# A change to a kernel

A Trainium2 kernel in Tile. Each change is traced through the code before it is run; then its result is given, and at the end why.

## The reference

~~~python
import math
import jax, jax.numpy as jnp
from jax import lax
import numpy as np
D_MODEL = 1024
BATCH = 1
SEQ = 4096
DEPTH = 1
D_HYENA = 768
D_LRU = 768
D_MIX = D_HYENA + D_LRU
N_HYENA_GROUPS = 12
N_LRU_HEADS = 12
LRU_HEAD_DIM = D_LRU // N_LRU_HEADS
D_IN = 4 * D_HYENA + 2 * D_LRU
HYENA_SHORT_CONV = 3
LRU_CONV = 4
FILTER_EMB_DIM = 33
FILTER_BANDS = (FILTER_EMB_DIM - 1) // 2
FILTER_HIDDEN = 64
FILTER_TARGET = 1e-2
FAST_DECAY_PCT = 0.3
SLOW_DECAY_PCT = 1.5
MIN_DECAY = math.log(FILTER_TARGET) / FAST_DECAY_PCT
MAX_DECAY = math.log(FILTER_TARGET) / SLOW_DECAY_PCT
LRU_C = 8.0
EPS = 1e-6
kernel_name = "hymba_hyena_rglru_bidir_block"
def _rmsnorm(x, g):
    xf = x.astype(jnp.float32)
    y = xf * lax.rsqrt(jnp.mean(xf * xf, axis=-1, keepdims=True) + EPS)
    return (y * g.astype(jnp.float32)).astype(x.dtype)
def _dwconv(u, w, b, pad_lo, pad_hi):
    L = u.shape[1]
    up = jnp.pad(u, ((0, 0), (pad_lo, pad_hi), (0, 0)))
    y = b
    for k in range(w.shape[0]):
        y = y + up[:, k:k + L, :] * w[k]
    return y
def _hyena_filter(L, w1, b1, f1, w2, b2, f2, w3, b3, f3, w4):
    f32 = jnp.float32
    t = jnp.linspace(0.0, 1.0, L, dtype=f32)[:, None]
    w = (2.0 * math.pi / L) * jnp.arange(L, dtype=f32)[:, None]
    f = jnp.linspace(1e-4, FILTER_BANDS - 1, FILTER_BANDS, dtype=f32)[None, :]
    z = jnp.concatenate([t, jnp.cos(w * f), -jnp.sin(w * f)], axis=-1)
    h = jnp.sin(f1.astype(f32) * (z @ w1.astype(f32) + b1.astype(f32)))
    h = jnp.sin(f2.astype(f32) * (h @ w2.astype(f32) + b2.astype(f32)))
    h = jnp.sin(f3.astype(f32) * (h @ w3.astype(f32) + b3.astype(f32)))
    h = h @ w4.astype(f32)
    deltas = jnp.linspace(MIN_DECAY, MAX_DECAY, D_HYENA, dtype=f32)
    window = jnp.exp(-t * jnp.abs(deltas)[None, :])
    h_fwd = h[:, :D_HYENA] * window
    h_bwd = h[:, D_HYENA:] * window
    k = jnp.concatenate([h_fwd, jnp.zeros((1, D_HYENA), f32), h_bwd[:0:-1]], axis=0)
    return k / (jnp.sum(jnp.abs(k), axis=0, keepdims=True) + EPS)
def _fft_conv(u, k):
    L = u.shape[1]
    U = jnp.fft.rfft(u, n=2 * L, axis=1)
    K = jnp.fft.rfft(k, n=2 * L, axis=0)
    return jnp.fft.irfft(U * K[None], n=2 * L, axis=1)[:, :L]
def _lin_comb(c1, c2):
    a1, b1 = c1
    a2, b2 = c2
    return a1 * a2, a2 * b1 + b2
def _rglru_dir(xb, wa, ba, wx, bx, lam):
    B, L, _ = xb.shape
    xh = xb.reshape(B, L, N_LRU_HEADS, LRU_HEAD_DIM)
    r = jax.nn.sigmoid(jnp.einsum('blhi,hij->blhj', xh, wa).reshape(B, L, D_LRU) + ba)
    i = jax.nn.sigmoid(jnp.einsum('blhi,hij->blhj', xh, wx).reshape(B, L, D_LRU) + bx)
    log_a = -LRU_C * r * jax.nn.softplus(-lam)
    a = jnp.exp(log_a)
    mult = jnp.sqrt(-jnp.expm1(2.0 * log_a))
    mult = mult.at[:, 0].set(1.0)
    _, h = lax.associative_scan(_lin_comb, (a, mult * (i * xb)), axis=1)
    return h
def setup_inputs(seed: int = 0) -> dict:
    key = jax.random.key(seed)
    ks = iter(jax.random.split(key, 40))
    f32 = jnp.float32
    def nrm(shape, scale):
        return jax.random.normal(next(ks), shape, f32) * scale
    x = jax.random.normal(next(ks), (BATCH, SEQ, D_MODEL), f32)
    a_c = jax.random.uniform(next(ks), (DEPTH, 2, D_LRU), f32, 0.9, 0.999)
    a_base = a_c ** (1.0 / LRU_C)
    lru_lam = jnp.log(a_base) - jnp.log1p(-a_base)
    return {
        "x": x,
        "norm_g": 1.0 + nrm((DEPTH, D_MODEL), 0.02),
        "w_in": nrm((DEPTH, D_MODEL, D_IN), D_MODEL ** -0.5),
        "hy_conv_w": nrm((DEPTH, HYENA_SHORT_CONV, 3 * D_HYENA), HYENA_SHORT_CONV ** -0.5),
        "hy_conv_b": nrm((DEPTH, 3 * D_HYENA), 0.02),
        "flt_w1": nrm((DEPTH, FILTER_EMB_DIM, FILTER_HIDDEN), FILTER_EMB_DIM ** -0.5),
        "flt_b1": nrm((DEPTH, FILTER_HIDDEN), 0.02),
        "flt_f1": 1.0 + nrm((DEPTH, FILTER_HIDDEN), 0.02),
        "flt_w2": nrm((DEPTH, FILTER_HIDDEN, FILTER_HIDDEN), FILTER_HIDDEN ** -0.5),
        "flt_b2": nrm((DEPTH, FILTER_HIDDEN), 0.02),
        "flt_f2": 1.0 + nrm((DEPTH, FILTER_HIDDEN), 0.02),
        "flt_w3": nrm((DEPTH, FILTER_HIDDEN, FILTER_HIDDEN), FILTER_HIDDEN ** -0.5),
        "flt_b3": nrm((DEPTH, FILTER_HIDDEN), 0.02),
        "flt_f3": 1.0 + nrm((DEPTH, FILTER_HIDDEN), 0.02),
        "flt_w4": nrm((DEPTH, FILTER_HIDDEN, 2 * D_HYENA), FILTER_HIDDEN ** -0.5),
        "hy_skip": nrm((DEPTH, D_HYENA), 0.5),
        "lru_conv_w": nrm((DEPTH, LRU_CONV, D_LRU), LRU_CONV ** -0.5),
        "lru_conv_b": nrm((DEPTH, D_LRU), 0.02),
        "lru_wa": nrm((DEPTH, 2, N_LRU_HEADS, LRU_HEAD_DIM, LRU_HEAD_DIM), LRU_HEAD_DIM ** -0.5),
        "lru_ba": nrm((DEPTH, 2, D_LRU), 0.02),
        "lru_wx": nrm((DEPTH, 2, N_LRU_HEADS, LRU_HEAD_DIM, LRU_HEAD_DIM), LRU_HEAD_DIM ** -0.5),
        "lru_bx": nrm((DEPTH, 2, D_LRU), 0.02),
        "lru_lam": lru_lam,
        "hy_out_g": 1.0 + nrm((DEPTH, D_HYENA), 0.02),
        "lru_out_g": 1.0 + nrm((DEPTH, D_LRU), 0.02),
        "w_out": nrm((DEPTH, D_MIX, D_MODEL), D_MIX ** -0.5),
        "final_g": 1.0 + nrm((D_MODEL,), 0.02),
    }
def reference(x, norm_g, w_in, hy_conv_w, hy_conv_b, flt_w1, flt_b1, flt_f1,
              flt_w2, flt_b2, flt_f2, flt_w3, flt_b3, flt_f3, flt_w4, hy_skip,
              lru_conv_w, lru_conv_b, lru_wa, lru_ba, lru_wx, lru_bx, lru_lam,
              hy_out_g, lru_out_g, w_out, final_g):
    f32 = jnp.float32
    L = x.shape[1]
    for l in range(DEPTH):
        xn = _rmsnorm(x, norm_g[l])
        proj = jnp.einsum('bld,de->ble', xn, w_in[l]).astype(f32)
        o = 0
        hy_in = proj[..., o:o + 3 * D_HYENA]; o += 3 * D_HYENA
        hy_gate = proj[..., o:o + D_HYENA]; o += D_HYENA
        lru_in = proj[..., o:o + D_LRU]; o += D_LRU
        lru_gate = proj[..., o:o + D_LRU]
        hy = _dwconv(hy_in, hy_conv_w[l].astype(f32), hy_conv_b[l].astype(f32), 1, 1)
        v = hy[..., :D_HYENA]
        x0 = hy[..., D_HYENA:2 * D_HYENA]
        x1 = hy[..., 2 * D_HYENA:]
        kfilt = _hyena_filter(L, flt_w1[l], flt_b1[l], flt_f1[l], flt_w2[l], flt_b2[l],
                              flt_f2[l], flt_w3[l], flt_b3[l], flt_f3[l], flt_w4[l])
        u = v * x1
        y_hy = x0 * (_fft_conv(u, kfilt) + hy_skip[l].astype(f32) * u)
        xb = _dwconv(lru_in, lru_conv_w[l].astype(f32), lru_conv_b[l].astype(f32), 1, 2)
        h_f = _rglru_dir(xb, lru_wa[l, 0].astype(f32), lru_ba[l, 0].astype(f32),
                         lru_wx[l, 0].astype(f32), lru_bx[l, 0].astype(f32),
                         lru_lam[l, 0].astype(f32))
        h_b = _rglru_dir(xb[:, ::-1], lru_wa[l, 1].astype(f32), lru_ba[l, 1].astype(f32),
                         lru_wx[l, 1].astype(f32), lru_bx[l, 1].astype(f32),
                         lru_lam[l, 1].astype(f32))[:, ::-1]
        y_lru = h_f + h_b
        y_cat = jnp.concatenate([
            _rmsnorm(y_hy, hy_out_g[l]) * jax.nn.silu(hy_gate),
            _rmsnorm(y_lru, lru_out_g[l]) * jax.nn.silu(lru_gate)], axis=-1)
        y = jnp.einsum('ble,ed->bld', y_cat.astype(x.dtype), w_out[l])
        x = x + y.astype(x.dtype)
    return _rmsnorm(x, final_g)
_drawn_inputs = setup_inputs
def setup_inputs(seed=0):
    import zlib
    import numpy as np
    out = dict(_drawn_inputs(seed))
    spreads = {}
    factors = {'norm_g': 3.19,
     'hy_conv_b': 4.44,
     'flt_b1': 8.0,
     'flt_f1': 8.0,
     'flt_b2': 8.0,
     'flt_f2': 8.0,
     'flt_b3': 8.0,
     'flt_f3': 64.0,
     'lru_ba': 25.488,
     'lru_bx': 23.331,
     'hy_out_g': 35.928,
     'lru_out_g': 33.237,
     'final_g': 7.85}
    for name, (base, spread) in spreads.items():
        noise = np.random.default_rng([zlib.crc32(name.encode()), seed]).standard_normal(out[name].shape)
        drawn = base * np.exp(spread * noise) if base else spread * noise
        out[name] = __import__('jax').numpy.asarray(drawn.astype(out[name].dtype))
    for name, factor in factors.items():
        out[name] = (out[name] * factor).astype(out[name].dtype)
    return out
~~~

## The kernel

This version passes the check below.

~~~python
import itertools
import math
from contextlib import ExitStack
import numpy as np
import concourse.bass as bass
import concourse.tile as tile
from concourse import mybir
from concourse.masks import make_identity
from concourse._compat import with_exitstack
F32 = mybir.dt.float32
F32R = mybir.dt.float32r
AF = mybir.ActivationFunctionType
ALU = mybir.AluOpType
PSUM = bass.MemoryType.PSUM
DRAM = bass.MemoryType.DRAM
P = 128
L = 4096
D = 1024
C = 768
CB = C // P
KT = D // P
TC = 512
NCH = L // TC
NX = 12
S3 = 0.85
AHEAD = 3
EPS = 1e-6
TWO_PI = 2.0 * math.pi
CW1 = 6.28125
CW2 = float(np.float32(np.floor((TWO_PI - CW1) * 2.0 ** 22) / 2.0 ** 22))
CW3 = float(np.float32(TWO_PI - CW1 - CW2))
MAGIC = 1.5 * 2.0 ** 23
PI_LO = 3.1415925
def shape_constants():
    f = np.float32
    t = np.linspace(0.0, 1.0, L, dtype=f)
    w = f(2.0 * math.pi / L) * np.arange(L, dtype=f)
    bands = np.linspace(1e-4, 15, 16, dtype=f)
    ang = (w[:, None] * bands[None, :]).astype(f).astype(np.float64)
    z = np.concatenate([t[:, None], np.cos(ang), -np.sin(ang)], 1).astype(f)
    zf = np.zeros((P, L), f)
    zf[:33] = z.T
    zf[64:97, 1:] = z[:0:-1].T
    tn = np.zeros((P, 64), f)
    tn[:64] = -t.reshape(64, 64)
    trev = np.ones(L, f)
    trev[1:] = t[:0:-1]
    tn[64:] = -trev.reshape(64, 64)
    lo, hi = math.log(1e-2) / 0.3, math.log(1e-2) / 1.5
    absd = np.abs(np.linspace(lo, hi, C, dtype=f))[None, :]
    pp = np.arange(128)[:, None].astype(np.float64)
    k1 = np.arange(64)[None, :].astype(np.float64)
    fa = np.zeros((128, 128))
    fa[:, :64] = np.cos(TWO_PI * pp * k1 / 128)
    fa[:, 64:] = -np.sin(TWO_PI * pp * k1 / 128)
    fa[:, 64] = np.cos(math.pi * pp[:, 0])
    j = np.arange(64)
    tb = np.zeros((128, 65, 128))
    ib = np.zeros((128, 65, 128))
    for k in range(65):
        th = TWO_PI * ((j[:, None] * (k + 128 * j[None, :])) % 8192) / 8192
        c, s = np.cos(th), np.sin(th)
        if k == 0 or k == 64:
            r = 0 if k == 0 else 64
            tb[r:r + 64, k, :64] = c
            tb[r:r + 64, k, 64:] = -s
        else:
            tb[:64, k, :64] = c
            tb[:64, k, 64:] = -s
            tb[64:, k, :64] = s
            tb[64:, k, 64:] = c
        wre = np.concatenate([c.T, s.T], 1)
        wim = np.concatenate([-s.T, c.T], 1)
        if k == 0:
            wre[:, 64:] = 0
            wim[:, 64:] = 0
        if k == 64:
            wre = np.concatenate([np.zeros((64, 64)), c.T], 1)
            wim = np.concatenate([np.zeros((64, 64)), -s.T], 1)
        ib[:64, k], ib[64:, k] = wre, wim
    p64 = np.arange(64)[None, :].astype(np.float64)
    kk = np.arange(64)[:, None].astype(np.float64)
    fi = np.zeros((128, 64))
    fi[:64] = 2 * np.cos(TWO_PI * kk * p64 / 128) / 8192
    fi[0] = 1.0 / 8192
    fi[64:] = -2 * np.sin(TWO_PI * kk * p64 / 128) / 8192
    fi[64] = np.cos(math.pi * p64[0]) / 8192
    return dict(c_zf=zf, c_tn=tn, c_absd=absd.astype(f), c_fa=fa.astype(f), c_tb=tb.astype(f),
                c_ib=ib.astype(f), c_fi=fi.astype(f))
@with_exitstack
def tile_hymba_block(ctx: ExitStack, tc: tile.TileContext, a: dict, out: bass.AP, dbg=None):
    nc = tc.nc
    dram = ctx.enter_context(tc.tile_pool(name="dram", bufs=1, space=DRAM))
    cst = ctx.enter_context(tc.tile_pool(name="cst", bufs=1))
    xs = [[dram.tile([P, 2, TC], F32, name=f"xs{n}_{kt}") for kt in range(KT)] for n in range(NCH)]
    xb_d = [dram.tile([P, L], F32, name=f"xbd{b}") for b in range(CB)]
    ut_d = dram.tile([L, C], F32, name="utd")
    x0_d = [dram.tile([P, L], F32, name=f"x0d{b}") for b in range(CB)]
    y_d = [[dram.tile([P, L], F32, name=f"yd{r}_{b}") for b in range(CB)] for r in range(2)]
    yf_d = [dram.tile([P, L], F32, name=f"yfd{b}") for b in range(CB)]
    s_d = [dram.tile([2, CB, P, TC], F32, name=f"sd{n}") for n in range(NCH)]
    ef_d = dram.tile([2, 64, 64, C], F32, name="efd")
    eu_d = dram.tile([2, 64, 64, C], F32, name="eud")
    ey_d = dram.tile([2, 64, 64, C], F32, name="eyd")
    ident = cst.tile([P, P], F32, name="ident")
    make_identity(nc, ident)
    ones = cst.tile([P, 1], F32, name="ones")
    nc.vector.memset(ones, 1.0)
    epsb = cst.tile([P, 1], F32, name="epsb")
    nc.vector.memset(epsb, EPS)
    rn = cst.tile([P, CB], F32, name="rn")
    main = ctx.enter_context(tc.tile_pool(name="main", bufs=1))
    psctx = ExitStack()
    pcfg = dict(pool=psctx.enter_context(tc.tile_pool(name="psa", bufs=1, space=PSUM)), mm=2, aux=2)
    right = ExitStack()
    xpool = right.enter_context(tc.tile_pool(name="xpool", bufs=1, side="right"))
    NW = 10
    def mm_ps():
        return pcfg["pool"].tile([P, TC], F32, name="mm", bufs=pcfg["mm"])
    def aux_ps():
        return pcfg["pool"].tile([P, 2, 512], F32, name="aux", bufs=pcfg["aux"])
    blocks = lambda ap: ap.rearrange("(b c) -> b c", c=P)
    rows2 = lambda ap: ap.rearrange("d (b c) -> (d b) c", c=P)
    groups = [
        [("ng", blocks(a["norm_g"][0]), 8), ("lcw", rows2(a["lru_conv_w"][0]), 24), ("lcb", blocks(a["lru_conv_b"][0]), 6),
         ("hcw", rows2(a["hy_conv_w"][0]), 54), ("hcb", blocks(a["hy_conv_b"][0]), 18)],
        [("ba", rows2(a["lru_ba"][0]), 12), ("bx", rows2(a["lru_bx"][0]), 12), ("lam", rows2(a["lru_lam"][0]), 12),
         ("hog", blocks(a["hy_out_g"][0]), 6), ("log", blocks(a["lru_out_g"][0]), 6)]
        + [(n, a["flt_" + n], 1) for n in ("b1", "f1", "b2", "f2", "b3", "f3")],
    ]
    par = {}
    def load_params(gi, eng):
        rows = cst.tile([P, P], F32, name="rows", bufs=2)
        nc.vector.memset(rows, 0.0)
        cols = cst.tile([P, P], F32, name=f"cols{gi}")
        r0 = 0
        for name, src, n in groups[gi]:
            w = src.shape[-1]
            for q in range(0, P, w):
                eng.dma_start(rows[r0:r0 + n, q:q + w], src)
            par[name] = (cols, r0)
            r0 += n
        ps = aux_ps()[:, 0, 0:P]
        nc.tensor.transpose(ps, rows, ident)
        nc.vector.tensor_copy(cols, ps)
    def prm(name, i):
        t, c0 = par[name]
        return t[:, c0 + i:c0 + i + 1]
    half_b = cst.tile([P, 24], F32, name="half_b")
    sp4 = cst.tile([P, 12], F32, name="sp4")
    nsp4 = cst.tile([P, 12], F32, name="nsp4")
    fb = cst.tile([P, 3], F32, name="fb")
    def derived_params():
        nc.vector.tensor_scalar(half_b, par["ba"][0][:, 0:24], 0.5, None, op0=ALU.mult)
        for li in range(3):
            nc.vector.tensor_tensor(fb[:, li:li + 1], prm(f"b{li + 1}", 0), prm(f"f{li + 1}", 0), ALU.mult)
        t = lambda n: cst.tile([P, 12], F32, name="sp_" + n)
        lam = par["lam"][0][:, par["lam"][1]:par["lam"][1] + 12]
        e = t("e")
        nc.scalar.activation(e, lam, AF.Abs)
        nc.scalar.activation(e, e, AF.Exp, scale=-1.0)
        s = t("s")
        nc.vector.tensor_scalar(s, e, 2.0, None, op0=ALU.add)
        nc.vector.reciprocal(s, s)
        nc.vector.tensor_tensor(s, e, s, ALU.mult)
        s2 = t("s2")
        nc.vector.tensor_tensor(s2, s, s, ALU.mult)
        acc = t("acc")
        nc.vector.memset(acc, 1.0 / 17)
        for k in range(15, 0, -2):
            nc.vector.tensor_tensor(acc, acc, s2, ALU.mult)
            nc.vector.tensor_scalar(acc, acc, 1.0 / k, None, op0=ALU.add)
        nc.vector.tensor_tensor(acc, acc, s, ALU.mult)
        nc.vector.tensor_scalar(e, lam, -1.0, 0.0, op0=ALU.mult, op1=ALU.max)
        nc.vector.scalar_tensor_tensor(acc, acc, 2.0, e, op0=ALU.mult, op1=ALU.add)
        nc.vector.tensor_scalar(sp4, acc, 4.0, None, op0=ALU.mult)
        nc.vector.tensor_scalar(nsp4, acc, -4.0, None, op0=ALU.mult)
    halo = cst.tile([P, 24, 3], F32, name="halo")
    nc.gpsimd.memset(halo, 0.0)
    def phase_x():
        tiles = []
        with tc.tile_pool(name="xp", bufs=1, side="right") as xp:
            for n in range(NCH):
                xt = [xp.tile([P, D], F32, name="xt", bufs=4) for _ in range(4)]
                ss = xp.tile([P, 4], F32, name="ss", bufs=2)
                for q in range(4):
                    t0 = n * TC + q * P
                    nc.sync.dma_start(xt[q], a["x"][0, t0:t0 + P, :])
                    sq = xp.tile([P, D], mybir.dt.bfloat16, name="sq", bufs=1)
                    nc.scalar.activation(sq, xt[q], AF.Square, accum_out=ss[:, q:q + 1])
                rt = xp.tile([P, 4], F32, name="rt", bufs=2)
                nc.scalar.activation(rt, ss, AF.Sqrt, bias=epsb, scale=1.0 / D)
                nc.vector.reciprocal(rt, rt)
                for q in range(4):
                    nc.vector.tensor_scalar(xt[q], xt[q], rt[:, q:q + 1], None, op0=ALU.mult)
                chunk = []
                for kt in range(KT):
                    ps = pcfg["pool"].tile([P, TC], F32, name="xt", bufs=1)
                    for q in range(4):
                        nc.tensor.transpose(ps[:, q * P:(q + 1) * P], xt[q][:, kt * P:(kt + 1) * P], ident)
                    g = prm("ng", kt)
                    x = xpool.tile([P, 2, TC], F32R, name="x", bufs=NX)
                    nc.scalar.activation(x[:, 0], ps, AF.Copy, scale=g)
                    nc.vector.scalar_tensor_tensor(x[:, 1], ps, g, x[:, 0].bitcast(F32), op0=ALU.mult, op1=ALU.subtract)
                    nc.sync.dma_start(xs[n][kt], x.bitcast(F32))
                    chunk.append(x)
                yield n, chunk
    def load_x(n):
        chunk = []
        for kt in range(KT):
            x = xpool.tile([P, 2, TC], F32R, name="x", bufs=NX)
            nc.sync.dma_start(x.bitcast(F32), xs[n][kt])
            chunk.append(x)
        return chunk
    def load_w(e):
        stg = xpool.tile([P, KT, P], F32, name="s4", bufs=2)
        nc.sync.dma_start(stg, a["w_in"][0][:, e * P:(e + 1) * P].rearrange("(k p) e -> p k e", p=P))
        w = main.tile([P, 2, KT, P], F32R, name="w", bufs=NW)
        nc.vector.tensor_copy(w[:, 0], stg)
        nc.vector.tensor_tensor(w[:, 1], stg, w[:, 0].bitcast(F32), ALU.subtract)
        return w
    def inproj(es, chunks=None):
        get = lambda n: load_x(n) if chunks is None else next(chunks)[1]
        nxt = get(0)
        wt = {e: load_w(e) for e in es}
        for n in range(NCH):
            x = nxt
            for i, e in enumerate(es):
                if i == AHEAD and n + 1 < NCH:
                    nxt = get(n + 1)
                w = wt[e]
                ps = mm_ps()
                for kt in range(KT):
                    nc.tensor.matmul(ps, lhsT=w[:, 0, kt, :], rhs=x[kt][:, 0], start=kt == 0, stop=False)
                    nc.tensor.matmul(ps, lhsT=w[:, 0, kt, :], rhs=x[kt][:, 1], start=False, stop=False)
                    nc.tensor.matmul(ps, lhsT=w[:, 1, kt, :], rhs=x[kt][:, 0], start=False, stop=kt == KT - 1)
                consume(n, e, ps)
                yield
        if chunks is not None:
            for _ in chunks:
                pass
    def conv(n, hi, ps, w, b):
        K = len(w)
        last = n == NCH - 1
        R = xpool.tile([P, TC + 8], F32, name="raw", bufs=2)
        nc.gpsimd.tensor_copy(R[:, 0:K - 1], halo[:, hi, 0:K - 1])
        nc.scalar.activation(R[:, K - 1:K - 1 + TC], ps, AF.Copy)
        if last:
            nc.gpsimd.memset(R[:, K - 1 + TC:TC + 2 * K - 3], 0.0)
        else:
            nc.gpsimd.tensor_copy(halo[:, hi, 0:K - 1], R[:, TC:TC + K - 1])
        skip = K - 2 if n == 0 else 0
        N = TC + (K - 2 if last else 0)
        y = xpool.tile([P, TC + 8], F32, name="cv", bufs=3)
        nc.scalar.activation(y[:, :N], R[:, 0:N], AF.Identity, scale=w[0], bias=b)
        for k in range(1, K):
            nc.vector.scalar_tensor_tensor(y[:, :N], R[:, k:k + N], w[k], y[:, :N], op0=ALU.mult, op1=ALU.add)
        return y, skip, N, n * TC - (K - 2)
    def store_conv(res, dst):
        y, skip, N, t0 = res
        nc.sync.dma_start(dst[:, t0 + skip:t0 + N], y[:, skip:N])
    hold = {}
    def store_u(b, res):
        y, skip, N, t0 = res
        dst = ut_d[:, b * P:(b + 1) * P]
        ps = pcfg["pool"].tile([P, 4, P], F32, name="tp", bufs=1)
        for q in range(4):
            nc.tensor.transpose(ps[:, q, :], y[:, q * P:(q + 1) * P], ident)
        th = xpool.tile([P, 4, P], F32, name="ut", bufs=2)
        nc.scalar.activation(th, ps, AF.Copy)
        if skip:
            nc.sync.dma_start(dst[0:P - 1], th[1:, 0, :])
            nc.sync.dma_start(dst[P - 1:4 * P - 1].rearrange("(q t) c -> t q c", t=P), th[:, 1:, :])
        else:
            nc.sync.dma_start(dst[t0:t0 + TC].rearrange("(q t) c -> t q c", t=P), th)
        if N > TC:
            ps = pcfg["pool"].tile([P, 4, P], F32, name="tp", bufs=1)
            nc.tensor.transpose(ps[0:1, 0, :], y[:, TC:TC + 1], ident)
            th = xpool.tile([P, 4, P], F32, name="ut", bufs=2)
            nc.scalar.activation(th[0:1, 0], ps[0:1, 0], AF.Copy)
            nc.sync.dma_start(dst[L - 1:L], th[0:1, 0])
    def consume(n, e, ps):
        if 24 <= e < 30:
            i = e - 24
            store_conv(conv(n, 18 + i, ps, [prm("lcw", 6 * k + i) for k in range(4)], prm("lcb", i)), xb_d[i])
        elif e < 18:
            r = conv(n, e, ps, [prm("hcw", 18 * k + e) for k in range(3)], prm("hcb", e))
            if e < 6:
                hold[e] = r
            elif e < 12:
                store_conv(r, x0_d[e - 6])
            else:
                y, N = r[0], r[2]
                nc.vector.tensor_tensor(y[:, :N], y[:, :N], hold.pop(e - 12)[0][:, :N], ALU.mult)
                store_u(e - 12, r)
        else:
            g = xpool.tile([P, TC + 8], F32, name="cv", bufs=3)
            nc.scalar.activation(g[:, :TC], ps, AF.Silu)
            r, i = (0, e - 18) if e < 24 else (1, e - 30)
            nc.sync.dma_start(s_d[n][r, i], g[:, :TC])
    def phase_lru():
        T = 1024
        NT = L // T
        with tc.tile_pool(name="lru", bufs=1) as lp:
            for b in range(CB):
                wg = lp.tile([P, 4, P], F32, name="wg")
                nc.gpsimd.memset(wg, 0.0)
                for d in range(2):
                    for gi, nm in enumerate(("lru_wa", "lru_wx")):
                        for hh in range(2):
                            nc.sync.dma_start(wg[64 * hh:64 * hh + 64, 2 * d + gi, 64 * hh:64 * hh + 64],
                                              a[nm][0, d, 2 * b + hh])
                for d in range(2):
                    c = d * CB + b
                    col = lambda t: t[:, c:c + 1]
                    order = list(range(NT)) if d == 0 else list(range(NT - 1, -1, -1))
                    prev = None
                    for pair in (order[0:2], order[2:4]):
                        part = []
                        for n in pair:
                            sl = slice(n * T, (n + 1) * T)
                            xb = lp.tile([P, T], F32, name="xb", bufs=2)
                            nc.sync.dma_start(xb, xb_d[b][:, sl])
                            aa = lp.tile([P, T], F32, name="aa", bufs=3)
                            bb = lp.tile([P, T], F32, name="bb", bufs=3)
                            th = lp.tile([P, T], F32, name="th", bufs=2)
                            m2 = lp.tile([P, T], F32, name="m2", bufs=2)
                            for gi, t in enumerate((th, bb)):
                                ps = aux_ps()
                                for h in range(2):
                                    nc.tensor.matmul(ps[:, h], lhsT=wg[:, 2 * d + gi, :], rhs=xb[:, h * 512:(h + 1) * 512],
                                                     start=True, stop=True)
                                nc.scalar.activation(t, ps.rearrange("p h t -> p (h t)"), AF.Tanh, scale=0.5,
                                                     bias=half_b[:, 12 * gi + c:12 * gi + c + 1])
                            nc.scalar.activation(aa, th, AF.Exp, scale=col(nsp4), bias=col(nsp4))
                            nc.scalar.activation(th, th, AF.Tanh, scale=col(sp4), bias=col(sp4))
                            nc.vector.tensor_tensor(m2, aa, aa, ALU.mult)
                            nc.vector.scalar_tensor_tensor(m2, m2, 1.0, th, op0=ALU.add, op1=ALU.mult)
                            nc.vector.scalar_tensor_tensor(bb, bb, 1.0, xb, op0=ALU.add, op1=ALU.mult)
                            part.append((n, sl, aa, bb, m2))
                            yield
                        for _, _, _, _, m2 in part:
                            nc.scalar.activation(m2, m2, AF.Sqrt, scale=0.25)
                        for n, sl, aa, bb, m2 in part:
                            if n == order[0]:
                                f = 0 if d == 0 else T - 1
                                nc.vector.memset(m2[:, f:f + 1], 0.5)
                            nc.vector.tensor_tensor(bb, bb, m2, ALU.mult)
                            if d == 0:
                                ini = 0.0 if prev is None else prev[:, T - 1:T]
                                nc.vector.tensor_tensor_scan(bb, aa, bb, ini, op0=ALU.mult, op1=ALU.add)
                                nc.sync.dma_start(yf_d[b][:, sl], bb)
                            else:
                                hf = lp.tile([P, T], F32, name="hf", bufs=1)
                                nc.sync.dma_start(hf, yf_d[b][:, sl])
                                ini = 0.0 if prev is None else prev[:, 0:1]
                                nc.vector.tensor_tensor_scan(bb[:, ::-1], aa[:, ::-1], bb[:, ::-1], ini,
                                                             op0=ALU.mult, op1=ALU.add)
                                nc.vector.tensor_tensor(hf, hf, bb, ALU.add)
                                nc.sync.dma_start(y_d[1][b][:, sl], hf)
                            prev = bb
                        yield
    NH = 384
    def hv(t):
        return t[:, :, 0:NH]
    def cv2(t):
        return t.rearrange("p (h c) -> p h c", h=2)
    def phase_filter():
        with ExitStack() as st:
            hid = []
            for i in range(2):
                t = main.tile([P, 2, KT, P], F32R, name="w", bufs=NW).bitcast(F32).rearrange("p a b c -> p (a b c)")
                nc.sync.dma_start(t, a["c_zf"][:, i * 2048:(i + 1) * 2048])
                hid.append(t)
            yield
            with tc.tile_pool(name="flm", bufs=1) as fm:
                T = 1024
                for li, (nm, kk_) in enumerate((("w1", 33), ("w2", 64), ("w3", 64))):
                    wb = fm.tile([P, P], F32, name="b" + nm)
                    nc.vector.memset(wb, 0.0)
                    nc.sync.dma_start(wb[0:kk_, 0:64], a["flt_" + nm][0])
                    nc.sync.dma_start(wb[64:64 + kk_, 64:], a["flt_" + nm][0])
                    for n in range(L // T):
                        hc = hid[n // 2][:, n % 2 * T:(n % 2 + 1) * T]
                        ps = aux_ps()
                        for q in range(2):
                            nc.tensor.matmul(ps[:, q], lhsT=wb, rhs=hc[:, q * 512:(q + 1) * 512], start=True, stop=True)
                        ar = fm.tile([P, T], F32, name="ar", bufs=2)
                        nc.scalar.activation(ar, ps.rearrange("p h t -> p (h t)"), AF.Identity, scale=prm(f"f{li + 1}", 0),
                                             bias=fb[:, li:li + 1])
                        kk = fm.tile([P, T], F32, name="kk", bufs=2)
                        nc.vector.tensor_scalar(kk, ar, 1.0 / TWO_PI, MAGIC, op0=ALU.mult, op1=ALU.add)
                        nc.vector.tensor_scalar(kk, kk, MAGIC, None, op0=ALU.subtract)
                        for cw in (CW1, CW2, CW3):
                            nc.vector.scalar_tensor_tensor(ar, kk, -cw, ar, op0=ALU.mult, op1=ALU.add)
                        nc.vector.tensor_scalar(ar, ar, PI_LO, -PI_LO, op0=ALU.min, op1=ALU.max)
                        nc.scalar.activation(hc, ar, AF.Sin)
                        yield
                nc.vector.memset(hid[0][64:, 0:1], 0.0)
            fw = st.enter_context(tc.tile_pool(name="flt", bufs=1))
            w4 = fw.tile([P, C], F32, name="w4")
            nc.sync.dma_start(w4[0:64, :], a["flt_w4"][0, :, 0:C])
            nc.sync.dma_start(w4[64:, :], a["flt_w4"][0, :, C:2 * C])
            absd = fw.tile([P, C], F32, name="absd")
            nc.sync.dma_start(absd, a["c_absd"].partition_broadcast(P)[:, 0, :])
            tn = fw.tile([P, 64], F32, name="tn")
            nc.sync.dma_start(tn, a["c_tn"])
            fa = fw.tile([P, P], F32, name="fa")
            nc.sync.dma_start(fa, a["c_fa"])
            lhs = []
            for i in range(3):
                t = fw.tile([P, 2, 64], F32, name=f"lh{i}")
                nc.gpsimd.memset(t, 0.0)
                lhs.append(t)
            hv3 = [t.rearrange("k (p j) -> k p j", j=64) for t in hid]
            ev = ef_d.rearrange("r k j c -> (r k) j c")
            JB = 1
            kw = fw.tile([P, JB + 1, C], F32, name="kw", bufs=2)
            nc.vector.memset(kw[:, JB, :], 0.0)
            for grp in list(range(1, 64 // JB)) + [0]:
                for jj in range(JB):
                    j = grp * JB + jj
                    lh = lhs[j % 3]
                    for i in range(2):
                        for q in range(2):
                            nc.gpsimd.tensor_copy(lh[64 * i:64 * i + 64, i, 32 * q:32 * q + 32],
                                                  hv3[q][64 * i:64 * i + 64, :, j])
                    win = fw.tile([P, C], F32, name="win", bufs=2)
                    nc.scalar.activation(win, absd, AF.Exp, scale=tn[:, j:j + 1])
                    ps = aux_ps()
                    for h in range(2):
                        nc.tensor.matmul(ps[:, h, :NH], lhsT=lh.rearrange("k h p -> k (h p)"), rhs=w4[:, h * NH:(h + 1) * NH],
                                         start=True, stop=True)
                    nc.vector.tensor_tensor(cv2(kw[:, jj]), hv(ps), cv2(win), ALU.mult)
                kn = fw.tile([P, JB + 1, C], F32, name="kw", bufs=2)
                acc = kn[:, JB, :]
                nc.vector.tensor_reduce(acc, kw.rearrange("p j c -> p c j"), axis=mybir.AxisListType.X, op=ALU.add,
                                        apply_absolute_value=True)
                if grp == 0:
                    pn = aux_ps()[:, 0, 0:CB]
                    for b in range(CB):
                        nc.tensor.matmul(pn[:, b:b + 1], lhsT=acc[:, b * P:(b + 1) * P], rhs=ones, start=True, stop=True)
                    nc.vector.tensor_scalar(rn, pn, EPS, None, op0=ALU.add)
                    nc.vector.reciprocal(rn, rn)
                    skr = fw.tile([P, C], F32, name="win", bufs=2)[0:1]
                    nc.sync.dma_start(skr, a["hy_skip"])
                    pr = aux_ps()
                    for h in range(2):
                        nc.tensor.matmul(pr[0:1, h, :NH], lhsT=ones, rhs=acc[:, h * NH:(h + 1) * NH], start=True, stop=True)
                    nc.vector.scalar_tensor_tensor(cv2(skr), hv(pr)[0:1], EPS, cv2(skr), op0=ALU.add, op1=ALU.mult)
                    nc.vector.tensor_tensor(kw[0:1, 0, :], kw[0:1, 0, :], skr, ALU.add)
                stg = fw.tile([P, JB, C], F32, name="stg", bufs=2)
                for jj in range(JB):
                    ps = aux_ps()
                    for h in range(2):
                        nc.tensor.matmul(ps[:, h, :NH], lhsT=fa, rhs=kw[:, jj, h * NH:(h + 1) * NH], start=True, stop=True)
                    nc.scalar.activation(cv2(stg[:, jj]), hv(ps), AF.Copy)
                nc.sync.dma_start(ev[:, grp * JB:(grp + 1) * JB, :], stg)
                kw = kn
                yield 0.8
    def phase_u():
        JB = 2
        with tc.tile_pool(name="uu", bufs=1) as up:
            f0 = up.tile([P, P], F32, name="f0")
            nc.sync.dma_start(f0[0:64], a["c_fa"][0:64])
            nc.sync.dma_start(f0[64:], a["c_fa"][0:64])
            fu = up.tile([P, 2, P], F32R, name="fu")
            nc.vector.tensor_copy(fu[:, 0], f0)
            nc.vector.tensor_tensor(fu[:, 1], f0, fu[:, 0].bitcast(F32), ALU.subtract)
            ev = eu_d.rearrange("r k j c -> (r k) j c")
            uv = ut_d.rearrange("(p j) c -> p j c", j=64)
            for g in range(64 // JB):
                ui = up.tile([64, JB, C], F32, name="uin", bufs=3)
                nc.sync.dma_start(ui, uv[:, g * JB:(g + 1) * JB, :])
                t = up.tile([P, JB, C], F32R, name="ut", bufs=2)
                nc.vector.tensor_copy(t[0:64], ui)
                nc.vector.tensor_tensor(t[64:], ui, t[0:64].bitcast(F32), ALU.subtract)
                stg = up.tile([P, JB, C], F32, name="ustg", bufs=3)
                for j in range(JB):
                    ps = aux_ps()
                    for h in range(2):
                        for w in range(2):
                            nc.tensor.matmul(ps[:, h, :NH], lhsT=fu[:, w], rhs=t[:, j, h * NH:(h + 1) * NH],
                                             start=w == 0, stop=w == 1)
                    nc.scalar.activation(cv2(stg[:, j]), hv(ps), AF.Copy)
                nc.sync.dma_start(ev[:, g * JB:(g + 1) * JB, :], stg)
                yield 3.0
    sgn = cst.tile([P, 1], F32, name="sgn")
    nc.vector.memset(sgn[0:64], -1.0)
    nc.vector.memset(sgn[64:], 1.0)
    def phase_mid():
        with tc.tile_pool(name="mid", bufs=1) as mp:
            def load(src, s, name):
                t = mp.tile([P, C], F32, name=name, bufs=3)
                nc.sync.dma_start(t, src[:, s].rearrange("r j c -> r j c"))
                return t
            def tabs(k):
                r = []
                for nm in ("c_tb", "c_ib"):
                    t = mp.tile([P, P], F32, name=nm, bufs=3)
                    nc.sync.dma_start(t, a[nm][:, k, :])
                    r.append(t)
                return r
            def dft(w, t):
                ps = aux_ps()
                for h in range(2):
                    nc.tensor.matmul(ps[:, h, :NH], lhsT=w, rhs=t[:, h * NH:(h + 1) * NH], start=True, stop=True)
                return hv(ps)
            def spectrum(ef, eu, tb):
                ph = dft(tb, ef)
                ha = mp.tile([P, C], F32, name="ha", bufs=2)
                hb = mp.tile([P, C], F32, name="hb", bufs=2)
                nc.scalar.activation(cv2(ha)[0:64], ph[0:64], AF.Copy)
                nc.vector.tensor_copy(cv2(ha)[64:], ph[0:64])
                nc.scalar.activation(cv2(hb)[64:], ph[64:], AF.Copy)
                nc.scalar.activation(cv2(hb)[0:64], ph[64:], AF.Copy)
                pu = dft(tb, eu)
                us = mp.tile([P, C], F32, name="us", bufs=2)
                nc.scalar.activation(cv2(us)[0:64], pu[64:], AF.Copy)
                nc.vector.tensor_copy(cv2(us)[64:], pu[0:64])
                r = mp.tile([P, C], F32, name="r", bufs=2)
                nc.vector.tensor_tensor(cv2(r), pu, cv2(ha), ALU.mult)
                nc.gpsimd.tensor_tensor(us, us, hb, ALU.mult)
                nc.vector.scalar_tensor_tensor(r, us, sgn, r, op0=ALU.mult, op1=ALU.add)
                return r
            def inverse(terms, s):
                ps = aux_ps()
                for h in range(2):
                    for m, (w, t) in enumerate(terms):
                        nc.tensor.matmul(ps[:, h, :NH], lhsT=w, rhs=t[:, h * NH:(h + 1) * NH], start=m == 0,
                                         stop=m == len(terms) - 1)
                o = mp.tile([P, C], F32, name="o", bufs=2)
                nc.scalar.activation(cv2(o), hv(ps), AF.Copy)
                nc.sync.dma_start(ey_d[:, s].rearrange("r j c -> r j c"), o)
            pend = None
            for k in range(64):
                ef, eu = load(ef_d, k, "ef"), load(eu_d, k, "eu")
                terms = []
                for kk in ((0, 64) if k == 0 else (k,)):
                    tb, ib = tabs(kk)
                    terms.append((ib, spectrum(ef, eu, tb)))
                    yield 1.5
                if pend is not None:
                    inverse(*pend)
                yield 1.5
                pend = (terms, k)
            inverse(*pend)
    def phase_iy():
        JB = 16
        with tc.tile_pool(name="iy", bufs=1) as ip:
            fi = ip.tile([P, 64], F32, name="fi")
            nc.sync.dma_start(fi, a["c_fi"])
            ev = ey_d.rearrange("r k j c -> (r k) j c")
            for b in range(CB):
                y = ip.tile([P, L], F32, name="yh", bufs=2)
                nc.sync.dma_start(y, x0_d[b])
                for g in range(64 // JB):
                    ps = aux_ps().rearrange("p h (j q) -> p (h j) q", q=64)
                    for j in range(JB):
                        if j % 8 == 0:
                            e = ip.tile([P, 8, P], F32, name="e", bufs=5)
                            j0 = g * JB + j
                            nc.sync.dma_start(e, ev[:, j0:j0 + 8, b * P:(b + 1) * P])
                        nc.tensor.matmul(ps[:, j, :], lhsT=e[:, j % 8, :], rhs=fi, start=True, stop=True)
                    v = y.rearrange("c (p j) -> c p j", j=64)[:, :, g * JB:(g + 1) * JB]
                    nc.vector.scalar_tensor_tensor(v, ps.rearrange("c j p -> c p j"), rn[:, b:b + 1], v,
                                                   op0=ALU.mult, op1=ALU.mult)
                    yield 5.5
                nc.sync.dma_start(y_d[0][b], y)
    def phase_out():
        T = 256
        with tc.tile_pool(name="oa", bufs=1) as oa, tc.tile_pool(name="ob", bufs=1, side="right") as ob:
            gfin = ob.tile([P, D], F32, name="gfin")
            nc.sync.dma_start(gfin, a["final_g"].partition_broadcast(P))
            wos = []
            for i in range(2 * CB):
                stg = ob.tile([P, D], F32, name="ostg", bufs=2)
                nc.sync.dma_start(stg, a["w_out"][0, i * P:(i + 1) * P, :])
                g = prm("hog", i) if i < CB else prm("log", i - CB)
                w = (main.tile([P, 2, KT, P], F32R, name="w", bufs=NW) if i < NW
                     else ob.tile([P, 2, KT, P], F32R, name=f"w{i}")).rearrange("p h k e -> p h (k e)")
                nc.scalar.activation(w[:, 0], stg, AF.Copy, scale=g)
                nc.vector.scalar_tensor_tensor(w[:, 1], stg, g, w[:, 0].bitcast(F32), op0=ALU.mult, op1=ALU.subtract)
                wos.append(w)
            for m in range(L // T):
                os_ = []
                for q in range(2):
                    o = ob.tile([P, D], F32, name="o", bufs=4)
                    nc.sync.dma_start(o, a["x"][0, m * T + q * P:m * T + (q + 1) * P, :])
                    os_.append(o)
                for r in range(2):
                    S = oa.tile([P, CB, T], F32, name="S", bufs=2)
                    y = oa.tile([P, CB, T], F32, name="y", bufs=2)
                    t0 = m * T % TC
                    nc.sync.dma_start(S, s_d[m * T // TC][r].rearrange("i p t -> p i t")[:, :, t0:t0 + T])
                    for b in range(CB):
                        nc.sync.dma_start(y[:, b, :], y_d[r][b][:, m * T:(m + 1) * T])
                    nc.vector.tensor_tensor(S, S, y, ALU.mult)
                    nc.scalar.activation(y, y, AF.Square)
                    A = oa.tile([P, 2, CB, T], F32R, name="A", bufs=2)
                    nc.scalar.activation(A[:, 0], S, AF.Copy)
                    nc.vector.tensor_tensor(A[:, 1], S, A[:, 0].bitcast(F32), ALU.subtract)
                    sy = oa.tile([P, T], F32, name="sy", bufs=2)
                    nc.vector.tensor_reduce(sy, y.rearrange("p b t -> p t b"), axis=mybir.AxisListType.X, op=ALU.add)
                    pss = mm_ps()[:, 0:2]
                    for q in range(2):
                        nc.tensor.matmul(pss[:, q:q + 1], lhsT=sy[:, q * P:(q + 1) * P], rhs=ones, start=True, stop=True)
                    rr = ob.tile([P, 2], F32, name="rr", bufs=4)
                    nc.scalar.activation(rr, pss, AF.Sqrt, scale=1.0 / C, bias=epsb)
                    nc.vector.reciprocal(rr, rr)
                    for q in range(2):
                        ps = aux_ps()
                        for h in range(2):
                            sl = slice(h * 512, (h + 1) * 512)
                            for b in range(CB):
                                w = wos[r * CB + b]
                                ht, lt = A[:, 0, b, q * P:(q + 1) * P], A[:, 1, b, q * P:(q + 1) * P]
                                nc.tensor.matmul(ps[:, h], lhsT=ht, rhs=w[:, 0, sl], start=b == 0, stop=False)
                                nc.tensor.matmul(ps[:, h], lhsT=ht, rhs=w[:, 1, sl], start=False, stop=False)
                                nc.tensor.matmul(ps[:, h], lhsT=lt, rhs=w[:, 0, sl], start=False, stop=b == CB - 1)
                        o = os_[q]
                        nc.vector.scalar_tensor_tensor(o, ps.rearrange("p h c -> p (h c)"), rr[:, q:q + 1], o,
                                                       op0=ALU.mult, op1=ALU.add)
                for q in range(2):
                    o = os_[q]
                    sq = ob.tile([P, D], F32, name="osq", bufs=2)
                    fs = ob.tile([P, 1], F32, name="fs", bufs=4)
                    nc.scalar.activation(sq, o, AF.Square, accum_out=fs)
                    nc.scalar.activation(fs, fs, AF.Sqrt, scale=1.0 / D, bias=epsb)
                    nc.vector.reciprocal(fs, fs)
                    nc.vector.scalar_tensor_tensor(sq, o, fs, gfin, op0=ALU.mult, op1=ALU.mult)
                    nc.sync.dma_start(out[0, m * T + q * P:m * T + (q + 1) * P, :], sq)
    uvp = lambda i: [i, 12 + i]
    def weave(*streams):
        st = [[g, n, 0.0] for g, n in streams]
        while st:
            x = min(st, key=lambda v: v[2] / v[1])
            try:
                w = next(x[0])
                x[2] += 1.0 if w is None else w
            except StopIteration:
                st.remove(x)
    flt = phase_filter()
    p1 = inproj([24, 25, 26, 27, 28, 29] + uvp(0), phase_x())
    load_params(0, nc.gpsimd)
    for _ in range(4):
        next(p1)
    load_params(1, nc.sync)
    derived_params()
    next(flt)
    weave((itertools.islice(p1, 20), 20), (itertools.islice(flt, 12), 12))
    weave((p1, 40), (flt, 32 * 1.6))
    weave((inproj(uvp(1) + uvp(2) + uvp(3) + uvp(4) + uvp(5)), 80), (phase_lru(), 72))
    psctx.close()
    pcfg.update(pool=psctx.enter_context(tc.tile_pool(name="psb", bufs=1, space=PSUM)), mm=2, aux=3)
    weave((itertools.chain(inproj(list(range(6, 12)) + [18, 19, 20]), inproj([21, 22, 23] + list(range(30, 36)))), 144),
          (itertools.chain(phase_u(), phase_mid(), phase_iy()), (32 * 3.0 + 64 * 3.0 + 24 * 5.5) * S3))
    right.close()
    phase_out()
    psctx.close()
    if dbg:
        for name, dst in dbg.items():
            src = dict(x0=x0_d, xb=xb_d, yh=y_d[0], yl=y_d[1])[name]
            for b in range(CB):
                nc.sync.dma_start(dst[b * P:(b + 1) * P], src[b])
_INS = ['x', 'norm_g', 'w_in', 'hy_conv_w', 'hy_conv_b', 'flt_w1', 'flt_b1', 'flt_f1', 'flt_w2', 'flt_b2', 'flt_f2',
        'flt_w3', 'flt_b3', 'flt_f3', 'flt_w4', 'hy_skip', 'lru_conv_w', 'lru_conv_b', 'lru_wa', 'lru_ba', 'lru_wx',
        'lru_bx', 'lru_lam', 'hy_out_g', 'lru_out_g', 'w_out', 'final_g']
def kernel(**inputs):
    import concourse.bacc as _bacc
    from concourse.bass_utils import run_bass_kernel_spmd as _run
    nc = _bacc.Bacc("TRN2", target_bir_lowering=False, num_devices=1)
    arrays, args = {}, {}
    given = {name: np.ascontiguousarray(inputs[name]) for name in _INS}
    given.update(shape_constants())
    for name, v in given.items():
        arrays[f"in_{name}_dram"] = v
        args[name] = nc.dram_tensor(f"in_{name}_dram", v.shape, mybir.dt.from_np(v.dtype), kind="ExternalInput").ap()
    out = nc.dram_tensor("out_0_dram", (1, L, D), F32, kind="ExternalOutput").ap()
    with tile.TileContext(nc, schedule_with_timeline_sim=True) as tc:
        tile_hymba_block(tc, args, out)
    r = _run(nc, [arrays], core_ids=[0])
    return r.results[0]["out_0_dram"]
~~~

## The check

Each version is built for the chip and then run in the instruction-level simulator with its race detector on. The run must end, and the outputs must be finite and agree with the reference within bounds. A version can fail by a data race, a semaphore race, a deadlock, NaN or inf, wrong values, a read of memory that it has not written, or a refusal by the build. The simulator fills memory that was never written with NaN and refuses most reads of bytes that still belong to an earlier tile. Tile gives a tile its slot at its first write; tiles of one tag take their slots in the order in which the code first writes them, while other ready work may be reordered; a deadlock over slots is found when the kernel is built.

## Change 1, to the kernel above

~~~diff
--- before.py
+++ after.py
@@ -22,7 +22,10 @@
 TC = 512
 NCH = L // TC
 NX = 12
-S3 = 0.85
+S3 = 1.0
+WU = 0.7
+WM = 0.15
+WI = 4
 AHEAD = 3
 EPS = 1e-6
 TWO_PI = 2.0 * math.pi
@@ -484,7 +487,7 @@
                                              start=w == 0, stop=w == 1)
                     nc.scalar.activation(cv2(stg[:, j]), hv(ps), AF.Copy)
                 nc.sync.dma_start(ev[:, g * JB:(g + 1) * JB, :], stg)
-                yield 3.0
+                yield WU
     sgn = cst.tile([P, 1], F32, name="sgn")
     nc.vector.memset(sgn[0:64], -1.0)
     nc.vector.memset(sgn[64:], 1.0)
@@ -539,10 +542,10 @@
                 for kk in ((0, 64) if k == 0 else (k,)):
                     tb, ib = tabs(kk)
                     terms.append((ib, spectrum(ef, eu, tb)))
-                    yield 1.5
+                    yield WM
                 if pend is not None:
                     inverse(*pend)
-                yield 1.5
+                yield WM
                 pend = (terms, k)
             inverse(*pend)
     def phase_iy():
@@ -565,7 +568,7 @@
                     v = y.rearrange("c (p j) -> c p j", j=64)[:, :, g * JB:(g + 1) * JB]
                     nc.vector.scalar_tensor_tensor(v, ps.rearrange("c j p -> c p j"), rn[:, b:b + 1], v,
                                                    op0=ALU.mult, op1=ALU.mult)
-                    yield 5.5
+                    yield WI
                 nc.sync.dma_start(y_d[0][b], y)
     def phase_out():
         T = 256
@@ -654,7 +657,7 @@
     psctx.close()
     pcfg.update(pool=psctx.enter_context(tc.tile_pool(name="psb", bufs=1, space=PSUM)), mm=2, aux=3)
     weave((itertools.chain(inproj(list(range(6, 12)) + [18, 19, 20]), inproj([21, 22, 23] + list(range(30, 36)))), 144),
-          (itertools.chain(phase_u(), phase_mid(), phase_iy()), (32 * 3.0 + 64 * 3.0 + 24 * 5.5) * S3))
+          (itertools.chain(phase_u(), phase_mid(), phase_iy()), (32 * WU + 129 * WM + 24 * WI) * S3))
     right.close()
     phase_out()
     psctx.close()
~~~

### Trace

1. The diff, hunk by hunk.
- Constants: `S3` goes from 0.85 to 1.0; `WU = 0.7`, `WM = 0.15`, `WI = 4` are new module names. No buffer.
- `phase_u`: `yield 3.0` becomes `yield WU`. Around it: tags `uin`, `ut`, `ustg`, PSUM tag `aux`, DRAM `ut_d`, `eu_d`.
- `phase_mid`: two `yield 1.5` become `yield WM`. Around it: `ef`, `eu`, `c_tb`, `c_ib`, `ha`, `hb`, `us`, `r`, `o`, `aux`.
- `phase_iy`: `yield 5.5` becomes `yield WI`. Around it: `yh`, `e`, `aux`.
- `weave` call: the total becomes `(32 * WU + 129 * WM + 24 * WI) * S3`.

2. Names. Is any of `WU`, `WM`, `WI` shadowed or used before definition? They are module globals; the functions use `w`, `wg`, `wt`, `wb`, `wos`, none in upper case. `S3` is read only in the weave call. Closed.

3. What the yields do. `weave` takes `x = min(st, key=lambda v: v[2] / v[1])`, calls `next`, and adds `w`. The value only chooses which generator is traced next; no instruction takes it. So the change alters the program order in which two streams are interleaved, and each stream's own order stays.

4. Counts. `phase_u` yields 64/2 = 32. `phase_mid`: k = 0 yields twice in the inner loop plus once, so 3; k = 1..63 yield 2 each, 126; in all 129. `phase_iy`: JB = 16, 4 groups × 6 blocks = 24. Total is 22.4 + 19.35 + 96 = 137.75. The inproj stream is 9 × 8 + 9 × 8 = 144. Both reach ratio 1.0 near the end; an exhausted stream is removed by `StopIteration`, so a miscounted total would also finish both.

5. The interleave by hand. Inproj advances 1/144 = 0.00694 per step. `phase_u` advances 0.7/137.75 = 0.00508, so 32 steps end at 0.1626, when about 23 inproj steps are done. Previously the total was (96 + 192 + 132) × 0.85 = 357, with 3/357 = 0.0084 per step, ending at 0.269, about 39 steps. `phase_mid` steps are 0.15/137.75 = 0.00109, six or seven per inproj step; 129 end at 0.303, about inproj step 44. `phase_iy` steps are 0.029, four inproj steps each, to the end. The changed order is dense mid work first, then sparse iy work.

6. Does any cross-stream dependency depend on the trace order? `phase_u` reads `ut_d`, whose writes come from `store_u` for e in 12..17. Those were all traced in the earlier weaves (`uvp(0)` in p1, `uvp(1..5)` in the third weave), which run to exhaustion first. `phase_mid` reads `ef_d`, written by `flt`, exhausted in the second weave. `eu_d` is written in the same chain before.

7. `phase_iy` reads `x0_d[b]`, and `x0_d` is written by `store_conv(r, x0_d[e - 6])` for e in 6..11, in this very weave's first inproj. Here trace order matters: a DMA traced before the store would read unwritten DRAM, and Tile would see a WAR rather than a RAW. When does the first `y` load come? `itertools.chain` enters `phase_iy` after mid's exhaustion, at ratio 0.3029. By then inproj has been selected while its ratio was below that: its count n satisfies n/144 ≥ about 0.302, so n is about 44. The first inproj has 9 es × 8 chunks = 72 steps, ending at ratio 0.5.

8. Which x0 bytes exist at 44 steps? The es order inside a chunk is 6..11, 18, 19, 20, nine steps per chunk. 44 steps are 4 full chunks (36) plus 8 of chunk 4. So `x0_d[0]` has columns from chunks 0..4 only: chunk 4 writes up to t0 + N with t0 = 4·512 − 1 = 2047, to column 2559. Columns 2559..4095 are not yet written in trace order.

9. Is the load a whole-row load? `nc.sync.dma_start(y, x0_d[b])` takes all of [P, 4096], traced at the start of block b, before any yield of that block. For b = 0 that is around inproj step 44. Could the exact tie order save it? Chunk 7's e = 6 step is number 64, ratio 63/144 = 0.4375 before it, far above 0.303. No rounding bridges that. Block 1 begins four yields later, at 0.303 + 4 × 0.029 = 0.419, near 60 or 61 steps: chunk 6 is in progress, chunk 7 missing as well. Block 2 begins at 0.535, past 72 steps, complete.

10. Did the earlier version pass this place? Its mid ended at (96 + 193.5)/357 = 0.811, at inproj step 117 of 144, after all 72. So the old weights supplied the order and the new ones remove it.

11. Does Tile's scheduling repair it? Tile tracks RAW, WAR and WAW through the access history as instructions are traced. At the load's trace, the later stores are absent from the history, so no RAW edge exists; the later stores to those columns get a WAR edge and must come after the load. The load therefore reads DRAM tile bytes no instruction has written, on every schedule.

12. Other effects, briefly. SBUF and PSUM: pools and `bufs` are unchanged and each opens in the same chain order, with `mid` closing before `iy` opens. In this weave the `cv` and `x` tags belong to inproj alone; `aux` with 3 buffers to the chain alone, `mm` to inproj. Each aux tile is evacuated before the next yield, so a slot cycle is not introduced. `s_d` and `y_d` are read only in `phase_out`, traced after.

13. The read bytes. Memory never written holds NaN in the simulator, and the check names a read of unwritten memory as its own failure. `x0_d` tiles have no initial fill anywhere; only `store_conv` writes them. The NaN would otherwise multiply into `v`, then `y_d[0]`, then the output; the first event is the DMA's read of unwritten DRAM.

14. Weighing. Names, counts, space and slots close. The finding of steps 7 to 11 is certain on every schedule: the load of `x0_d[0]` precedes the stores of chunks 5 to 7. The forecast is a failure met first as a read of never-written memory, with NaN in the output as the second possible label if the read itself is let through.

Verdict before the run: it reads memory that it has not written, or goes out of bounds (chance of passing: 3 in 100).

### Result

The version produced NaN or inf.

~~~text
NonfiniteError: x0d0_131 has 196736 nan elements, 37.5244140625%
~~~

## Trying a fix

Steps 7 to 9 found it. The message's `x0d0_131` is `x0_d[0]`, and 196736 elements over 128 rows are 1537 columns, which is 4096 − 2559. A repair must trace all six `x0_d` stores before `phase_iy`; a boundary between weaves ensures that.

~~~diff
--- before.py
+++ after.py
@@ -657,6 +657,7 @@
     psctx.close()
     pcfg.update(pool=psctx.enter_context(tc.tile_pool(name="psb", bufs=1, space=PSUM)), mm=2, aux=3)
-    weave((itertools.chain(inproj(list(range(6, 12)) + [18, 19, 20]), inproj([21, 22, 23] + list(range(30, 36)))), 144),
-          (itertools.chain(phase_u(), phase_mid(), phase_iy()), (32 * WU + 129 * WM + 24 * WI) * S3))
+    weave((inproj(list(range(6, 12)) + [18, 19, 20]), 144),
+          (itertools.chain(phase_u(), phase_mid()), (32 * WU + 129 * WM + 24 * WI) * S3))
+    weave((inproj([21, 22, 23] + list(range(30, 36))), 72), (phase_iy(), 24 * WI * S3))
     right.close()
     phase_out()
~~~

The first `weave` returns only after all 72 projection steps, so every `x0_d` column and every `ey_d` slice has its store traced before `phase_iy` loads it. The new weights and the dense start stay. No pool, tag or `bufs` changes, and each stream keeps its own order. After about step 44 the first projection runs alone, which adds no slot wait. The small remaining risk is a slot or scheduling fault that the NaN hid. Chance of passing: 93 in 100.

The patched version passed the check.

The run confirms that the patched version passes the check (it was not run on a chip). The patch cures the fault through the `weave` boundary. "A repair must trace all six `x0_d` stores before `phase_iy`" is too strong: each of the six tiles takes eight stores, and they need to precede only that tile's own load. Given up: about 28 projection steps have no `phase_iy` step among them, and the later 72 carry all 24.

## Why change 1 failed

The deciding rule is in the language's dependency tracking: accesses are recorded as instructions are traced, so stores traced after a load give it no read-after-write edge. Before the change only the weights protected the load; no line enforced the order. A chip is harmed too: by the code, the load precedes those stores and takes stale DRAM bytes (not run).

The trace in hindsight. Steps 7 to 9 decided it. The message confirms which chunks were stored, but not the exact step: any inproj step count from 37 to 45 would give the same number. The result also settles the doubt left in step 14: the simulator reported the fault as NaN elements in the DRAM tile that the load reads, rather than as a refusal of an unwritten read. Step 14's first label, and the verdict that repeats it, named the wrong kind of failure; the run gave NaN, which the message places in `x0_d[0]` and not in the output. Step 11's missing edge is borne out. Step 9's block 1, also read too early, was not reached by the message; the patched version begins every block after the 72 steps. Step 7's ratio 0.3029 should be 0.3031, which changes no step count.

To carry over. When the weights of an interleaver that fixes trace order change, recompute at which producer step each load of a consumer is traced, and check that every store that load needs, over the whole range it reads, has been traced by then.
